# A change to a kernel

A Trainium2 kernel in raw Bass for eight cores. Each change is traced through the code before it is run; then its result is given, and at the end why.

## The inputs

From the reference program:

~~~python
D_MODEL = 1024
BATCH = 1
SEQ = 512
DEPTH = 2
CHUNK = 64
N_A_LAYERS = DEPTH // 2
N_B_LAYERS = DEPTH - N_A_LAYERS
D_FF = 2816
D_RNN = D_MODEL
LRU_BLOCKS = 4
LRU_BLOCK_W = D_RNN // LRU_BLOCKS
CONV_WIDTH = 4
LRU_C = 8.0
N_HEADS = 16
N_KV_HEADS = 2
HEAD_DIM = 64
Q_PER_KV = N_HEADS // N_KV_HEADS
WINDOW = 128
WINDOW_CHUNKS = WINDOW // CHUNK
BAND = WINDOW_CHUNKS * CHUNK
ROPE_THETA = 500000.0
ROPE_DIM = HEAD_DIM // 4
EPS = 1e-6
MASK_VALUE = -1e30
kernel_name = "yoco_rglru_swa_sink_macaron"
_drawn_inputs = setup_inputs
def setup_inputs(seed: int = 0) -> dict:
    key = jax.random.key(seed)
    ks = jax.random.split(key, 20)
    f32 = jnp.float32
    def nrm(k, shape, fan_in):
        return jax.random.normal(k, shape, f32) * (fan_in ** -0.5)
    def gain(k, shape):
        return 1.0 + 0.01 * jax.random.normal(k, shape, f32)
    a0 = jax.random.uniform(ks[10], (N_A_LAYERS, D_RNN), f32, 0.9, 0.999)
    return {
        "x": jax.random.normal(ks[0], (BATCH, SEQ, D_MODEL), f32),
        "ffn_norm": gain(ks[1], (DEPTH, 2, D_MODEL)),
        "ffn_w_gu": nrm(ks[2], (DEPTH, 2, D_MODEL, 2 * D_FF), D_MODEL),
        "ffn_w_down": nrm(ks[3], (DEPTH, 2, D_FF, D_MODEL), D_FF),
        "mix_norm": gain(ks[4], (DEPTH, D_MODEL)),
        "lru_w_in": nrm(ks[5], (N_A_LAYERS, D_MODEL, 2 * D_RNN), D_MODEL),
        "lru_conv_w": nrm(ks[6], (N_A_LAYERS, CONV_WIDTH, D_RNN), CONV_WIDTH),
        "lru_conv_b": 0.01 * jax.random.normal(ks[7], (N_A_LAYERS, D_RNN), f32),
        "lru_gate_w": nrm(ks[8], (N_A_LAYERS, 2, LRU_BLOCKS, LRU_BLOCK_W, LRU_BLOCK_W), LRU_BLOCK_W),
        "lru_gate_b": 0.01 * jax.random.normal(ks[9], (N_A_LAYERS, 2, D_RNN), f32),
        "lru_a_param": jnp.log(a0) - jnp.log1p(-a0),
        "lru_w_out": nrm(ks[11], (N_A_LAYERS, D_RNN, D_MODEL), D_RNN),
        "kv_norm": gain(ks[12], (D_MODEL,)),
        "w_kv": nrm(ks[13], (D_MODEL, 2 * N_KV_HEADS * HEAD_DIM), D_MODEL),
        "attn_w_q": nrm(ks[14], (N_B_LAYERS, D_MODEL, N_HEADS * HEAD_DIM), D_MODEL),
        "attn_sinks": 0.5 * jax.random.normal(ks[15], (N_B_LAYERS, N_HEADS), f32),
        "attn_w_o": nrm(ks[16], (N_B_LAYERS, N_HEADS * HEAD_DIM, D_MODEL), N_HEADS * HEAD_DIM),
        "final_norm": gain(ks[17], (D_MODEL,)),
    }
def setup_inputs(seed=0):
    import zlib
    import numpy as np
    out = dict(_drawn_inputs(seed))
    spreads = {}
    factors = {'ffn_norm': 6.748,
     'mix_norm': 8.0,
     'lru_conv_b': 3.726,
     'lru_gate_b': 8.0,
     'kv_norm': 31.914,
     'attn_sinks': 8.0,
     'final_norm': 32.96}
    for name, (base, spread) in spreads.items():
        noise = np.random.default_rng([zlib.crc32(name.encode()), seed]).standard_normal(out[name].shape)
        drawn = base * np.exp(spread * noise) if base else spread * noise
        out[name] = __import__('jax').numpy.asarray(drawn.astype(out[name].dtype))
    for name, factor in factors.items():
        out[name] = (out[name] * factor).astype(out[name].dtype)
    return out
~~~

## The kernel

This version passes the check below. Parts that the changes do not touch are left out, as marked.

~~~python
from contextlib import ExitStack
import numpy as np
import concourse.bass as bass
from concourse import mybir
F32 = mybir.dt.float32
F32R = mybir.dt.float32r
ALU = mybir.AluOpType
ACT = mybir.ActivationFunctionType
AX_X = mybir.AxisListType.X
CORES = 8
CHUNK_OF_CORE = (0, 7, 2, 5, 1, 6, 3, 4)
P = 128
S = 512
D = 1024
DT = D // P
F = 2816
FT = F // P
CHUNK = 64
BAND = 2 * CHUNK
OWN = S - CHUNK
# ... lines 21 to 28 left out
BLK = DT * P
HALF = BLK // 2
# ... lines 31 to 33 left out
PARTS = ((0, 6), (6, 8), (14, 8))
assert sum(n for _, n in PARTS) == FT
V_FFN, V_MIX, V_KV, V_FINAL, V_CONVW, V_CONVB, V_GATEB, V_A = 0, 32, 48, 56, 64, 96, 104, 120
V_SINK = 128
V_END = V_SINK + 8
T_ID, T_FOLD, T_KCOS, T_KSIN, T_QCOS, T_QSIN = 0, 128, 192, 208, 224, 240
T_RESET, T_MASK, T_END = 256, 264, 264 + 2 * BAND
# ... lines 41 to 49 stand in the diff
GU_BLOCKS = sum(CHUNK_BLOCKS)
FFN_BLOCKS = GU_BLOCKS + FT
KV_BLOCKS = 2
FFN = [OUT + DT, OUT + DT + FFN_BLOCKS]
# ... lines 54 to 59 left out
PROJ = [(OUT, DT, BAND, 1.0), (FFN[0] + GU_BLOCKS, FT, BAND, 0.5), (KV + KV_BLOCKS, FT, CHUNK, 0.5),
# ... lines 61 to 65 left out
GAINS = [(V_FFN + 8, BAND), (V_FFN + 16, CHUNK), (V_MIX + 8, CHUNK), (V_FFN + 24, CHUNK), (V_FINAL, CHUNK)]
SUMS = [2, 6, 10, 14, 16]
M_GATE, M_FFN, M_KV, M_Q = 0, (1, 2, 5), 3, 4
KV_STREAM = FFN[1] + 10
# ... lines 70 to 84 stand in the diff
def raw_places():
    windows = {(name, n): window for name, list_of in RAW_PLACES.items() for n, window in enumerate(list_of)}
    freed = {place: before for place, (before, _) in windows.items()}
    places = []
    for b in range(N_BLOCKS):
        free = [place for place, (before, until) in windows.items() if (before < 0 or before < b - LEAD) and b < until]
# ... lines 91 to 95 left out
LOADS = [sum(PLACE[n] == PLACE[b] for n in range(b + 1)) for b in range(N_BLOCKS)]
def chunk_ends(f):
    return {FFN[f] + sum(CHUNK_BLOCKS[:c + 1]) - 1: c for c in range(N_CHUNKS)}
def block_columns(b):
    for (_, n), at in zip(PARTS, DOWN1):
        if at <= b < at + DT:
            return n * P
    return BLK
def pieces(b):
    return [slice(0, HALF), slice(HALF, BLK)] if b == N_BLOCKS - 1 else [slice(0, block_columns(b))]
def rest_on_pool(b):
    return RING <= b < XB[2]
POOL_RESTS = {b: sum(rest_on_pool(n) for n in SPLITS if n < b) for b in SPLITS}
DVE_RESTS = {b: sum(not rest_on_pool(n) for n in SPLITS if n < b) for b in SPLITS}
# ... lines 110 to 113 left out
    half = ROPE // 2
    inv = np.power(np.float32(THETA), -np.arange(0, ROPE, 2, dtype=np.float32) / np.float32(ROPE)).astype(np.float32)
    for first, at in ((chunk - 1, T_KCOS), (chunk, T_QCOS)):
# ... lines 117 to 127 left out
def trunk_program(nc, x, params, weights, tables, out):
    with ExitStack() as ctx:
        def sb(name, shape, dt=F32, where=ctx):
            return where.enter_context(nc.sbuf_tensor(name, shape, dt))
        def sem(name):
            return ctx.enter_context(nc.semaphore(name))
        h = sb("h", [P, DT, S])
        raw_early = sb("raw_early", [P, RAW_EARLY, BLK])
        h_band = sb("h_band", [P, DT, BAND])
        rstd = sb("rstd", [P, S])
        sqsum = sb("sqsum", [P, S])
        sq = sb("sq", [P, 2, S])
        tmp = sb("tmp", [P, 4, S])
        tab = sb("tab", [P, T_END])
        vec = sb("vec", [P, V_END])
# ... lines 143 to 150 left out
        rs = sb("rs", [P, 8])
        with ExitStack() as part:
# ... lines 153 to 158 left out
            lru_x = sb("lru_x", [P, 4, S], where=part)
            band_g = sb("band_g", [P, DT, BAND], where=part)
            th = sb("th", [P, 2, S], where=part)
            lru_r = sb("lru_r", [P, 4, S], where=part)
            lru_i = sb("lru_i", [P, 4, S], where=part)
# ... lines 164 to 171 left out
        with ExitStack() as part:
# ... lines 173 to 175 left out
            silu_t = sb("silu_t", [P, 2, S], where=part)
            gu = sb("gu", [P, 2, 2, S], where=part)
            sqs = sb("sqs", [P, 2, BAND], where=part)
# ... lines 179 to 189 left out
        prob = gu[:, 1, :, :].rearrange("p a (u t) -> p a u t", t=BAND)
        prob_turned = silu_t[:, :, :].rearrange("p a (u t) -> p a u t", t=BAND)
        q_turned = po[:, 0:DT * CHUNK].rearrange("p (k t) -> p k t", t=CHUNK)
        gained = tmp[:, :, :].rearrange("p (n a) s -> p n (a s)", n=2).rearrange("p n (k t) -> p n k t", t=BAND)
        def raw(b):
# ... lines 195 to 199 left out
            if name == "last":
                return raw_last[:, :]
            if name.startswith("slot"):
# ... lines 203 to 209 stand in the diff
        hgv_hi, hgv_lo, actv_hi, actv_lo = (prefix(t) for t in (hg_hi, hg_lo, act_hi, act_lo))
        band_products = products[:, :].rearrange("p (k s) -> p k s", s=BAND)
        own_products = products[:, 0:FT * CHUNK].rearrange("p (k s) -> p k s", s=CHUNK)
# ... lines 213 to 219 stand in the diff
        asq = [tmp[:, 2 + t % 2, :] for t in range(DT)]
        k_turned = sqsum[:, :].rearrange("p (v a t) -> p v a t", v=KV_HEADS, a=2)
        raw_loaded = {place: sem("raw_loaded_" + place[0] + str(place[1])) for place in sorted(set(PLACE))}
# ... lines 223 to 231 left out
        w_used = sem("w_used")
# ... lines 233 to 240 left out
        hg_split = sem("hg_split")
# ... lines 242 to 244 left out
        band_copied = sem("band_copied")
        band_gained = sem("band_gained")
# ... lines 247 to 250 left out
        gate_drained = sem("gate_drained")
        lru_decay = sem("lru_decay")
        lru_starts = sem("lru_starts")
        lru_gated = sem("lru_gated")
        lru_m2 = sem("lru_m2")
# ... lines 256 to 261 stand in the diff
        proj_copied_a = sem("proj_copied_a")
        proj_copied_b = sem("proj_copied_b")
        proj_turned = sem("proj_turned")
# ... lines 265 to 271 left out
        rs_ready = sem("rs_ready")
# ... lines 273 to 304 left out
        def wait_taken(engine, b):
            if b in SPLITS:
                wait_rest(engine, b)
            else:
                engine.wait_ge(w_used, b + 1)
        def wait_left(engine, n):
            last = max(b for b in range(N_BLOCKS) if PLACE[b] == ("first", n))
            wait_taken(engine, last)
        def weight_rest(engine, unit, b, done):
            hi, lo = weight_slot(b)
            cols = slice(0, block_columns(b))
            engine.wait_ge(w_rounded, SPLITS.index(b) + 1)
# ... lines 317 to 324 left out
        def columns(tokens):
            return slice(S - tokens, S)
        @block.sync
        def _(sp):
            def load(b):
# ... lines 330 to 332 left out
                elif place == "act":
                    sp.wait_ge(w_used, LRU0)
                elif place == "prefix":
                    sp.wait_ge(hg_split, 2 * DT)
                    sp.wait_ge(band_copied, 1)
                elif place == "hg":
                    sp.wait_ge(w_used, XB[DT - 1] + 1)
                elif place.startswith("slot"):
                    sp.wait_ge(w_used, LAST_IN_SLOT[int(place[-1])] + 1)
                elif place == "last":
                    sp.wait_ge(y_product, len(Y_PIECES))
# ... lines 344 to 355 left out
        def _(pool):
# ... lines 357 to 359 left out
            def inverse_root(n):
                pool.wait_ge(ms_ready, n + 1)
                nc.gpsimd.tensor_tensor(rs[:, n:n + 1], mean_sq[:, n:n + 1], minus_half[:, :],
                                        ALU.pow).then_inc(rs_ready, 1)
# ... lines 364 to 373 left out
        def _(act):
            def round_weights(b):
                for n in split_behind(b):
                    if b >= 0:
                        act.wait_ge(w_used, b + 1)
                    cols = slice(0, block_columns(n))
                    act.wait_ge(raw_loaded[PLACE[n]], 16 * LOADS[n])
                    nc.scalar.activation(weight_slot(n)[0][:, cols], raw(n)[:, cols], ACT.Copy).then_inc(w_rounded, 1)
            def gain_head(gain, o):
                nc.scalar.activation(hgv_hi[:, o, :], h[:, o, :], ACT.Copy,
                                     scale=vec[:, gain + o:gain + o + 1]).then_inc(hg_rounded, 1)
            def square(norm, o):
                act.wait_ge(sq_summed, 9 * norm + o)
                nc.scalar.activation(sq[:, o % 2, :], h[:, o, :], ACT.Square).then_inc(squared, 1)
            def root(norm):
                act.wait_ge(rms_summed, norm + 1)
                nc.scalar.activation(rstd[:, :], bank[7][:, :], ACT.Sqrt, bias=eps[:, 0:1],
                                     scale=1.0 / D).then_inc(rooted, 1)
            act.dma_start(vec[:, :], params).then_inc(params_loaded, 16)
# ... lines 393 to 396 left out
            act.dma_start(tab[:, :], tables).then_inc(tables_loaded, 16)
            act.wait_ge(params_loaded, 16)
            for o in range(DT):
                act.wait_ge(x_loaded[o], 16)
                gain_head(V_FFN, o)
                if o == 0:
                    round_weights(-RING)
            round_weights(1 - RING)
            for o in range(DT):
                square(0, o)
                if o in (3, 7):
                    round_weights(2 + o // 4 - RING)
            act.wait_ge(consts_set, 2)
            root(0)
            for part, (first, tiles) in enumerate(PARTS):
                for t in range(tiles):
                    b = GU1[part] + 2 * t
                    n = first + t
                    act.wait_ge(drained, b + 1)
                    nc.scalar.activation(tmp[:, 1, :], tmp[:, 0, :], ACT.Silu).then_inc(silu_done, 1)
                    round_weights(b)
# ... lines 418 to 424 stand in the diff
                    b = DOWN1[part] + o
                    if part == len(PARTS) - 1:
                        act.wait_ge(drained, b + 1)
                        square(1, o)
                        gain_head(V_MIX, o)
                    round_weights(b)
            def first_tap(t):
                if t in (0, 2):
                    wait_left(act, t // 2)
                if t >= 4:
                    act.wait_ge(w_used, GATE[(t - 4) // 2] + 1)
                    act.wait_ge(lru_gated, t - 3)
                act.wait_ge(drained, LRU0 + t + 1)
                nc.scalar.activation(lru_x[:, t % 4, :], xpad[:, t % 2, 0:S], ACT.Identity,
                                     bias=vec[:, V_CONVB + t:V_CONVB + t + 1],
                                     scale=vec[:, V_CONVW + t:V_CONVW + t + 1]).then_inc(conv_first, 1)
            def gate(hb, n):
                g, t = n // 2, 2 * hb + n % 2
# ... lines 443 to 449 stand in the diff
                    act.wait_ge(gate_done, 3 * hb + n + 1)
                else:
                    act.wait_ge(w_used, GATE[hb] + 1)
                nc.scalar.activation((lru_i if g else lru_r)[:, t % 4, :], gate_bank(hb, n)[:, :], ACT.Tanh,
                                     bias=half_gate_b[:, 8 * g + t:8 * g + t + 1],
                                     scale=0.5).then_inc(gate_drained, 1)
            def decay(t):
                if t == 0:
                    wait_left(act, 3)
                if t >= 2:
                    act.wait_ge(lru_m2, t - 1)
# ... lines 461 to 466 stand in the diff
                decay(2 * hb)
                decay(2 * hb + 1)
            def roots_m2(hb):
                for t in (2 * hb, 2 * hb + 1):
                    act.wait_ge(lru_m2, t + 1)
                    nc.scalar.activation(m2[t], m2[t], ACT.Sqrt, scale=0.25).then_inc(lru_root, 1)
            nc.scalar.activation(warm[:, :], ones[:, 0:1], ACT.Sqrt)
            root(1)
            act.wait_ge(lru_const, LRU_CONST_STEPS)
            round_weights(XB[0])
# ... lines 477 to 489 stand in the diff
            gate(0, 2)
            gate(0, 3)
            roots_m2(0)
            first_tap(4)
            round_weights(XB[4])
            first_tap(5)
            round_weights(XB[5])
            gate(1, 0)
            gate(1, 1)
# ... lines 499 to 506 stand in the diff
            decays(2)
# ... lines 508 to 513 stand in the diff
            gate(3, 2)
            gate(3, 3)
            roots_m2(3)
            def projection_step(p, i):
                first, blocks, tokens, scale = PROJ[p]
                if i == A_END[p]:
                    act.wait_ge(w_used, first + i + 1)
                    nc.scalar.activation(po[:, 0:HALF], bank[4][:, :], ACT.Copy).then_inc(proj_copied_a, 1)
# ... lines 522 to 525 left out
            def squares(p, half):
                tokens = PROJ[p][2]
                tiles = slice(4 * half, 4 * half + 4)
                act.wait_ge(h_added, 2 * p + half + 1)
                nc.scalar.activation(stream_sq[:, tiles, 0:tokens], h_band[:, tiles, BAND - tokens:BAND],
                                     ACT.Square).then_inc(own_squared, 1)
            def ffn(f):
                p = (1, 2, 4)[f]
                ends = chunk_ends(f)
                def drain_gates(b):
                    c = ends[b]
                    cols = CHUNKS[c][1]
                    act.wait_ge(w_used, b + 1)
                    act.wait_ge(rs_ready, M_FFN[f] + 1)
                    column = rs[:, M_FFN[f]:M_FFN[f] + 1]
                    nc.scalar.activation(silu_t[:, c % 2, 0:cols], bank[2 * (c % 2)][:, 0:cols], ACT.Silu,
                                         scale=column).then_inc(g_drained, 1)
# ... lines 543 to 574 left out
            def attention():
# ... lines 576 to 599 left out
                act.wait_ge(w_used, Q + 4)
                nc.scalar.activation(q_tok[:, 0:HALF], bank[0][:, :], ACT.Copy).then_inc(q_drained, 1)
# ... lines 602 to 622 left out
            nc.scalar.activation(last_rstd[:, 0, :], bank[0][:, 0:CHUNK], ACT.Sqrt, bias=eps[:, 0:1],
                                 scale=1.0 / D).then_inc(rooted, 1)
# ... lines 625 to 628 left out
        def _(dve):
            def split_weights(b):
                for n in split_behind(b):
                    if not rest_on_pool(n):
                        weight_rest(dve, nc.vector, n, w_rest_dve)
            def add_square(norm, o):
                dve.wait_ge(squared, DT * norm + o + 1)
                dve.wait_ge(sq_summed, 9 * norm + o + 1)
                nc.vector.tensor_tensor(sqsum[:, :], sqsum[:, :], sq[:, o % 2, :], ALU.add).then_inc(sq_summed, 1)
            def gain_rest(norm, gain, o):
                dve.wait_ge(hg_rounded, DT * norm + o + 1)
                nc.vector.scalar_tensor_tensor(hgv_lo[:, o, :], h[:, o, :], vec[:, gain + o:gain + o + 1],
                                               hgv_hi[:, o, :].bitcast(F32), ALU.mult,
                                               ALU.subtract).then_inc(hg_split, 1)
# ... lines 643 to 646 left out
            def drain_scaled(dst, b, g):
                dve.wait_ge(w_used, b + 1)
# ... lines 649 to 654 left out
            def lru_constants():
# ... lines 656 to 674 left out
                lc_op(nc.vector.tensor_scalar(nsink[:, :], vec[:, V_SINK:V_SINK + 8], -1.0, None, ALU.mult))
                lc_op(nc.vector.tensor_scalar(half_gate_b[:, :], vec[:, V_GATEB:V_GATEB + 2 * DT], 0.5, None, ALU.mult))
# ... lines 677 to 679 left out
            for o in range(DT):
                gain_rest(0, V_FFN, o)
                if o == 0:
                    split_weights(-RING)
            split_weights(1 - RING)
            for o in range(DT):
                add_square(0, o)
                if o in (3, 7):
                    split_weights(2 + o // 4 - RING)
            invert(0)
            for part, (first, tiles) in enumerate(PARTS):
                for t in range(tiles):
                    b, n = GU1[part] + 2 * t, first + t
                    drain_scaled(tmp[:, 0, :], b, b)
                    split_weights(b)
                    drain_scaled(tmp[:, 2, :], b + 1, b + 1)
                    dve.wait_ge(silu_done, n + 1)
                    dve.wait_ge(drained, b + 2)
                    nc.vector.tensor_tensor(tmp[:, 3, :], tmp[:, 1, :], tmp[:, 2, :], ALU.mult).then_inc(act_product, 1)
                    split_weights(b + 1)
# ... lines 700 to 706 stand in the diff
                    nc.vector.memset(sqsum[:, :], 0.0).then_inc(sq_summed, 1)
                for o in range(DT):
                    b = DOWN1[part] + o
                    dve.wait_ge(w_used, b + 1)
                    nc.vector.scalar_tensor_tensor(h[:, o, :], bank[b % BANKS][:, :], 0.5, h[:, o, :], ALU.mult,
                                                   ALU.add).then_inc(drained, 1)
                    if last and o:
                        add_square(1, o - 1)
                        gain_rest(1, V_MIX, o - 1)
                    if not last:
                        split_weights(b)
            dve.wait_ge(drained, LRU0)
# ... lines 719 to 735 stand in the diff
                    dve.wait_ge(conv_done, t - 1)
                nc.vector.tensor_tensor(xpad[:, t % 2, CONV - 1:CONV - 1 + S], bank[2 + t % 2][:, :], rstd[:, :],
                                        ALU.mult).then_inc(drained, 1)
            def conv(t):
                dve.wait_ge(conv_first, t + 1)
                x_out = lru_x[:, t % 4, :]
                for k in range(1, CONV):
                    if k > 1:
                        dve.wait_ge(conv_step, (CONV - 2) * t + k - 1)
# ... lines 745 to 766 stand in the diff
                    dve.wait_ge(lru_root, t + 1)
                    dve.wait_ge(lru_gated, t + 1)
                    nc.vector.tensor_tensor(u, m2[t], u, ALU.mult).then_inc(lru_u, 1)
                    dve.wait_ge(lru_u, t + 1)
# ... lines 771 to 785 stand in the diff
            drain_conv_input(0)
            split_weights(XB[0])
            conv(0)
            drain_conv_input(1)
# ... lines 790 to 824 stand in the diff
                tiles = slice(4 * half, 4 * half + 4)
                dve.wait_ge(proj_turned, 2 * p + half + 1)
                nc.vector.scalar_tensor_tensor(
                    h_band[:, tiles, cols], bank[6 + half][:, 0:4 * tokens].rearrange("p (k t) -> p k t", t=tokens),
                    scale, h_band[:, tiles, cols], ALU.mult, ALU.add).then_inc(h_added, 1)
                gain, t = GAINS[p]
                dve.wait_ge(h_added, 2 * p + half + 1)
                nc.vector.tensor_tensor(
                    gained[:, 0, tiles, 0:t], h_band[:, tiles, BAND - t:BAND],
                    vec[:, gain + 4 * half:gain + 4 * half + 4].unsqueeze(2).broadcast_to([P, 4, t]),
                    ALU.mult).then_inc(h_gained, 1)
            def sum_squares(p, half):
# ... lines 837 to 839 left out
                nc.vector.tensor_reduce(sqs[:, half, 0:tokens], stream_sq[:, 4 * half:4 * half + 4, 0:tokens]
                                        .rearrange("p k t -> p t k"), AX_X, ALU.add).then_inc(own_summed, 1)
                if steps == 2:
                    dve.wait_ge(own_summed, SUMS[p] - 2 * steps + half * steps + 1)
                    nc.vector.tensor_scalar(sqd[:, half, :, :], sqs[:, half, tokens - CHUNK:tokens].unsqueeze(1)
                                            .broadcast_to([P, 2, CHUNK]), 1.0, None, ALU.mult).then_inc(own_summed, 1)
            def projection_step(p, i):
                first, blocks, tokens, scale = PROJ[p]
# ... lines 848 to 851 left out
            def projection_end(p):
                first, blocks, tokens, scale = PROJ[p]
                dve.wait_ge(w_used, first + blocks)
                nc.vector.tensor_scalar(po[:, HALF:D], bank[5][:, :], 1.0, None, ALU.mult).then_inc(proj_copied_b, 1)
# ... lines 856 to 859 left out
            def mean_square(n):
# ... lines 861 to 863 left out
                nc.vector.tensor_scalar(mean_sq[:, n:n + 1], bank[7][:, n:n + 1], 1.0 / D, EPS, ALU.mult,
                                        ALU.add).then_inc(ms_ready, 1)
            def rotate(heads, n_heads, cos, first, at=0):
# ... lines 867 to 875 left out
                dve.wait_ge(rope_step, first + 3)
                nc.vector.tensor_tensor(heads[:, :, 0:ROPE], a, b, ALU.add).then_inc(rope_step, 1)
                dve.wait_ge(rope_step, first + 4)
            def keys_and_values():
                dve.wait_ge(w_used, KV + KV_BLOCKS)
                dve.wait_ge(rs_ready, M_KV + 1)
                nc.vector.tensor_scalar(kv_tok[:, :, :, :].rearrange("p a v d -> p (a v d)"), bank[0][:, 0:2 * P],
                                        rs[:, M_KV:M_KV + 1], None, ALU.mult).then_inc(kv_drained, 1)
# ... lines 884 to 891 left out
            def ffn(f):
                p = (1, 2, 4)[f]
                ends = chunk_ends(f)
                def drain_chunk(b):
                    c = ends[b]
                    n, cols = N_CHUNKS * f + c, CHUNKS[c][1]
                    dve.wait_ge(w_used, b + 1)
                    dve.wait_ge(rs_ready, M_FFN[f] + 1)
# ... lines 900 to 937 left out
            def attention():
                def largest(i):
# ... lines 940 to 947 left out
                    nc.vector.tensor_tensor(arg, vec[:, V_SINK + 4 * i:V_SINK + 4 * i + 4], neg,
                                            ALU.add).then_inc(soft_step, 1)
                def normalize(i):
                    es, sums, den, inv = (stat[:, i, r, :] for r in range(3, 7))
                    dve.wait_ge(exped, i + 1)
                    nc.vector.tensor_tensor(den, sums, es, ALU.add).then_inc(norm_step, 1)
# ... lines 954 to 965 left out
                dve.wait_ge(w_used, Q + DT)
                dve.wait_ge(q_drained, 1)
                nc.vector.tensor_scalar(q_tok[:, HALF:D], bank[1][:, :], 1.0, None, ALU.mult).then_inc(q_drained, 1)
                rotate_queries(1)
                dve.wait_ge(rs_ready, 5)
# ... lines 971 to 991 left out
            for tiles in OUT_HALVES:
                nc.vector.tensor_tensor(gained[:, 1, tiles, 0:CHUNK], gained[:, 0, tiles, 0:CHUNK],
                                        last_rstd[:, 1, :].unsqueeze(1).broadcast_to([P, DT // 2, CHUNK]),
                                        ALU.mult).then_inc(out_ready, 1)
        @block.tensor
        def _(pe):
            ident = tab[:, T_ID:T_ID + P]
            fold = tab[:, T_FOLD:T_FOLD + CHUNK]
# ... lines 1000 to 1010 left out
            def ring_group(b, k_tiles, x_hi, x_lo, ready):
                if b >= BANKS:
                    pe.wait_ge(drained, b + 1 - BANKS)
                wait_rest(pe, b)
                group(weight_slot(b), bank[b % BANKS], k_tiles, x_hi, x_lo, ready, w_used)
            def sum_prefix_squares(norm):
                pe.wait_ge(sq_summed, 9 * (norm + 1))
# ... lines 1018 to 1029 stand in the diff
            def conv_inputs(t):
                pe.wait_ge(drained, LRU0 + t - 1)
                wait_rest(pe, XB[t])
                group(weight_slot(XB[t]), bank[2 + t % 2], DT, hgv_hi, hgv_lo,
                      (lambda k: pe.wait_ge(hg_split, DT + k + 1)) if t == 0 else None, w_used)
            def wait_loaded(b):
                pe.wait_ge(raw_loaded[PLACE[b]], 16 * LOADS[b])
            def gate_up_block(b, n_k, k0, x, dst, cols, ready):
                wait_loaded(b)
                for k in range(k0, k0 + n_k):
                    if ready is not None:
                        ready(k)
                    for n in range(2):
                        at = (2 * (k - k0) + n) * cols
                        mm = nc.tensor.matmul(dst[n * CHUNK:(n + 1) * CHUNK, 0:cols], x[:, k, :], raw(b)[:, at:at + cols],
                                              start=(k == 0), stop=(k == DT - 1))
                mm.then_inc(w_used, 1)
            def paired_block(b, k0, k_tiles, x, dst, ready):
                wait_loaded(b)
                for n in range(2):
# ... lines 1050 to 1052 left out
                    mm = nc.tensor.matmul(dst[n * CHUNK:(n + 1) * CHUNK, :], x[:, k0 + n, :],
                                          raw(b)[:, n * HALF:(n + 1) * HALF], start=(k0 == 0), stop=(k0 + 2 == k_tiles))
                mm.then_inc(w_used, 1)
            def whole_block(b, n_k, k0, k_tiles, x, banks, cols, ready):
                wait_loaded(b)
                groups = len(banks)
                for k in range(k0, k0 + n_k):
                    if ready is not None:
                        ready(k)
                    for n, dst in enumerate(banks):
                        at = ((k - k0) * groups + n) * cols
                        mm = nc.tensor.matmul(dst[:, 0:cols], x[:, k, :], raw(b)[:, at:at + cols], start=(k == 0),
                                              stop=(k == k_tiles - 1))
                mm.then_inc(w_used, 1)
            def key_value_block(n):
                wait_loaded(KV + n)
                for k in range(4 * n, 4 * n + 4):
                    at = (k - 4 * n) * 2 * P
                    mm = nc.tensor.matmul(bank[0][:, 0:2 * P], gained[:, 1, k, :], raw(KV + n)[:, at:at + 2 * P],
                                          start=(k == 0), stop=(k == DT - 1))
                mm.then_inc(w_used, 1)
            def gates(hb):
                wait_loaded(GATE[hb])
                pe.wait_ge(conv_done, 2 * hb + 2)
                for n in range(4):
                    g, ot = n // 2, n % 2
                    if hb == 3 and n < 2:
                        pe.wait_ge(drained, LRU0 + DT - 1 + n)
                    elif hb:
                        pe.wait_ge(gate_drained, 4 * (hb - 1) + n + 1)
                    for k in range(2):
                        at = g * 512 + k * 256 + ot * P
                        mm = nc.tensor.matmul(gate_bank(hb, n)[:, :], raw(GATE[hb])[:, at:at + P],
                                              lru_x[:, (2 * hb + k) % 4, :], start=(k == 0), stop=(k == 1))
                    mm.then_inc(gate_done if n < 3 else w_used, 1)
            def turn_gate(half):
                pe.wait_ge(gelu_done, half + 1)
                for k in range(4):
                    at = (4 * half + k) * P
                    mm = nc.tensor.transpose(bank[half][:, k * P:(k + 1) * P], gate_tok[:, at:at + P], ident)
                mm.then_inc(gate_turned, 1)
            def keep_clock(n):
                for _ in range(n):
                    nc.tensor.matmul(bank[5][:, 0:2 * BAND], ident, tab[:, T_MASK:T_END], start=True, stop=True)
            conv_inputs(0)
# ... lines 1098 to 1111 stand in the diff
            conv_inputs(4)
            conv_inputs(5)
            gates(1)
# ... lines 1115 to 1121 stand in the diff
                return nc.tensor.matmul(dst, src, fold, start=True, stop=True)
            def turn_projection(p, half):
                tokens = PROJ[p][2]
                pe.wait_ge((proj_copied_a, proj_copied_b)[half], p + 1)
                for k in range(4):
                    at = (4 * half + k) * P
                    mm = turn(bank[6 + half][:, k * tokens:(k + 1) * tokens], po[:, at:at + P], tokens)
                mm.then_inc(proj_turned, 1)
            def project(p, x, ready, after=None):
                first, blocks, tokens, scale = PROJ[p]
                for i, (half, k) in enumerate(HALVES[p]):
                    if tokens == BAND:
                        whole_block(first + i, 2, k, blocks, x, bank[4 + half:5 + half], HALF, ready)
                    else:
                        paired_block(first + i, k, blocks, x, bank[4 + half], ready)
                    if after is not None:
                        after(first + i)
                    if i == A_END[p] + (2 if blocks == FT else 1):
                        turn_projection(p, 0)
# ... lines 1141 to 1146 left out
            def ffn(f):
                p = (0, 1, 3)[f]
                tokens = BAND if f == 0 else CHUNK
# ... lines 1150 to 1204 left out
                project((1, 2, 4)[f], own_products if f else band_products,
                        lambda k: pe.wait_ge(products_ready, N_CHUNKS * f + k * P // S + 1), after_projection)
            def attention():
                def fold_queries(i):
                    pe.wait_ge(rope_step, 8 + 4 * i)
                    for k in range(4):
                        at = i * HALF + k * P
# ... lines 1212 to 1226 left out
                def values(i):
                    pe.wait_ge(probs_ready, i + 1)
                    for u in range(4):
                        mm = nc.tensor.transpose(bank[i][:, u * BAND:(u + 1) * BAND], prob[:, i, u, :], ident)
# ... lines 1231 to 1247 left out
                mask(1)
                fold_queries(1)
                scores(1)
                keep_clock(14)
                values(0)
                values(1)
            project(0, y_f32, lambda k: pe.wait_ge(y_product, k // 2 + 1))
            ffn(0)
            ffn(1)
            attention()
            project(3, own_o, lambda k: pe.wait_ge(o_ready, k // 4 + 1))
            ffn(2)
            turn_projection(4, 1)
            pe.wait_ge(own_summed, SUMS[-1])
# ... lines 1262 to 1265 left out
def weight_stream(inputs):
# ... lines 1267 to 1270 left out
    def put_rows(first, w):
# ... lines 1272 to 1274 left out
        stream[first:first + n] = flat.reshape(n, per, P, w.shape[1]).transpose(0, 2, 1, 3).reshape(n, P, BLK)
    def put_halves(first, w, order):
        for i, (half, k) in enumerate(order):
            part = w[k * P:(k + 2) * P, half * HALF:(half + 1) * HALF]
            stream[first + i] = part.reshape(2, P, HALF).transpose(1, 0, 2).reshape(P, BLK)
    w_gu, w_down = inputs["ffn_w_gu"].reshape(4, D, 2 * F), inputs["ffn_w_down"].reshape(4, F, D)
    for (first, tiles), gu, down in zip(PARTS, GU1, DOWN1):
        for n in range(2 * tiles):
            put_tile(gu + n, w_gu[0], (first + n // 2) * P + (F if n % 2 else 0))
# ... lines 1284 to 1289 left out
    for hb in range(4):
# ... lines 1291 to 1331 left out
~~~

## The check

Each version is built for the chip and then run in the instruction-level simulator with its race detector on. The run must end, and the outputs must be finite and agree with the reference within bounds. A version can fail by a data race, a semaphore race, a deadlock, NaN or inf, wrong values, a read of memory that it has not written, or a refusal by the build. The simulator fills memory that was never written with NaN and refuses most reads of bytes that still belong to an earlier tile. The race detector takes semaphore waits and drains, with what follows from them, as order. Queue order serves between TensorE's matmuls and transposes, except in the row-tile case below; on another engine it does not order a compute instruction's write after an earlier compute instruction's read, whatever the distance. It also counts as data races, when nothing orders them, two engines on one PSUM bank and 32-partition quadrant, reads included; two matmuls from different row tiles of one tiling mode into one bank and quadrant; and two Pool instructions in which different Q7 cores both read or both write the same 16 partitions, the cores being counted from each operand's start partition. A wait on an engine's compute instruction covers its earlier compute instructions. Most reads of SBUF or PSUM bytes last written under another tensor's name are refused, padding included.

## Change 1, to the kernel above

~~~diff
--- before.py
+++ after.py
@@ -41,9 +41,9 @@
 GU1 = [sum(2 * n + DT for _, n in PARTS[:i]) for i in range(len(PARTS))]
 DOWN1 = [GU1[i] + 2 * n for i, (_, n) in enumerate(PARTS)]
 LRU0 = DOWN1[-1] + DT
-XB = [LRU0 + n for n in (0, 1, 10, 11, 13, 14, 16, 17)]
-YB = [LRU0 + 2 + n for n in range(DT)]
-GATE = [LRU0 + n for n in (12, 15, 18, 19)]
+XB = [LRU0 + n for n in (0, 1, 2, 3, 5, 6, 8, 9)]
+YB = [LRU0 + 11 + n for n in range(DT)]
+GATE = [LRU0 + n for n in (4, 7, 10, 19)]
 OUT = GATE[-1] + 1
 CHUNKS = [(c * S, min(S, F - c * S)) for c in range(-(-F // S))]
 CHUNK_BLOCKS = [DT * 2 * n // BLK for _, n in CHUNKS]
@@ -70,15 +70,17 @@
 TURN_BEHIND = 4
 HALF_B_BEHIND = (0, 1, 0)
 LRU_CONST_STEPS = 27
+SQUARED_ON_DVE = (4, 5, 6, 7)
+DECAYS = [sum(2 if n in SQUARED_ON_DVE else 3 for n in range(t)) for t in range(DT + 1)]
 SPLITS = [*range(LRU0), *XB]
 W_SLOT = {b: n % RING for n, b in enumerate(SPLITS)}
-for late, same in ((6, 4), (7, 5)):
-    W_SLOT[XB[late]] = W_SLOT[XB[same]]
+for t in range(2, DT):
+    W_SLOT[XB[t]] = W_SLOT[XB[t - 2]]
 SPLIT_BEHIND = {b: max((n for n in SPLITS if n < b and W_SLOT[n] == W_SLOT[b]), default=b - RING) for b in SPLITS}
 LAST_IN_SLOT = [max(b for b in SPLITS if W_SLOT[b] == n) for n in range(RING)]
 LEAD = 9
 RAW_PLACES = {"early": [(-1, N_BLOCKS)] * RAW_EARLY, "more": [(-1, N_BLOCKS)] * 3,
-              "first": [(-1, until) for until in (LRU0 + 2, XB[3] + 1, LRU0 + 2, XB[3] + 1, XB[3] + 1, XB[5] + 1,
+              "first": [(-1, until) for until in (LRU0 + 2, XB[3] + 1, XB[3] + 1, XB[3] + 1, XB[3] + 1, XB[5] + 1,
                                                   XB[3] + 1, XB[5] + 1, LRU0 + 2)],
               "act": [(LRU0 - 1, N_BLOCKS)] * 8, "prefix": [(LRU0, N_BLOCKS)] * 4, "hg": [(XB[DT - 1], N_BLOCKS)] * 8,
               "last": [(OUT + 4, N_BLOCKS)]} | {"slot" + str(n): [(LAST_IN_SLOT[n], N_BLOCKS)] * 2 for n in range(RING)}
@@ -203,7 +205,7 @@
                 return raw_ring[:, int(name[-1]) + n * RING, :]
             return {"hg": raw_hg, "act": raw_act, "first": raw_first, "more": raw_more}[name][:, n, :]
         bank = [ctx.enter_context(nc.psum_tensor(f"bank{n}", [P, S], F32)) for n in range(8)]
-        Y_PIECES = tuple(slice(t, t + 2) for t in range(0, DT, 2))
+        Y_PIECES = (slice(0, 4), slice(4, 6), slice(6, 8))
         OUT_HALVES = (slice(0, DT // 2), slice(DT // 2, DT))
         def prefix(t):
             return t[:, :].rearrange("p (k s) -> p k s", k=DT)
@@ -213,7 +215,7 @@
         band_x = gained[:, 0, :, :]
         own_x = gained[:, 0, :, 0:CHUNK]
         own_o = own_products[:, 0:DT, :]
-        gate_tok = sq[:, :, :].rearrange("p a s -> p (a s)")
+        gate_tok = band_g[:, :, :].rearrange("p k t -> p (k t)")
         y_f32 = sq[:, :, :].rearrange("p a (t s) -> p (a t) s", s=BAND)
         stream_sq = sq[:, :, :].rearrange("p a s -> p (a s)").rearrange("p (k t) -> p k t", t=BAND)
         m2 = [tmp[:, t % 2, :] for t in range(DT)]
@@ -256,6 +258,8 @@
         lru_root = sem("lru_root")
         lru_u = sem("lru_u")
         lru_scanned = sem("lru_scanned")
+        lru_banded = sem("lru_banded")
+        lru_squared = sem("lru_squared")
         gelu_done = sem("gelu_done")
         gate_turned = sem("gate_turned")
         y_product = sem("y_product")
@@ -418,7 +422,7 @@
                     round_weights(b + 1)
                     act.wait_ge(act_product, n + 1)
                     nc.scalar.activation(actv_hi[:, t, :], tmp[:, 3, :], ACT.Copy).then_inc(act_rounded, 1)
-                    if n == 0:
+                    if n == PARTS[0][1]:
                         act.wait_ge(lru_const, 2)
                         nc.scalar.activation(lc[:, 2, :], lc[:, 1, :], ACT.Exp, scale=-1.0).then_inc(lru_const_exp, 1)
                 for o in range(DT):
@@ -443,7 +447,7 @@
                 if hb < 2 and n % 2 == 0:
                     wait_left(act, 4 + 2 * g + hb)
                 if t >= 4 and g == 0:
-                    act.wait_ge(y_product, (t - 4) // 2 + 1)
+                    act.wait_ge(lru_banded, t - 3)
                 elif t >= 4:
                     act.wait_ge(lru_scanned, t - 3)
                 if n < 3:
@@ -461,6 +465,8 @@
                 act.wait_ge(gate_drained, 4 * (t // 2) + t % 2 + 1)
                 r = lru_r[:, t % 4, :]
                 for dst, fn, row in ((th[:, t % 2, :], ACT.Tanh, 10), (asq[t], ACT.Exp, 3), (r, ACT.Exp, 11)):
+                    if row == 3 and t in SQUARED_ON_DVE:
+                        continue
                     nc.scalar.activation(dst, r, fn, bias=lc[:, row, t:t + 1],
                                          scale=lc[:, row, t:t + 1]).then_inc(lru_decay, 1)
             def decays(hb):
@@ -477,13 +483,10 @@
             first_tap(0)
             round_weights(XB[1])
             first_tap(1)
-            act.wait_ge(rs_ready, 1)
-            act.wait_ge(w_used, YB[-1] + 1)
-            for half in range(2):
-                nc.scalar.activation(gate_tok[:, half * S:(half + 1) * S], bank[half][:, :], ACT.Gelu_apprx_tanh,
-                                     scale=rs[:, 0:1]).then_inc(gelu_done, 1)
             first_tap(2)
+            round_weights(XB[2])
             first_tap(3)
+            round_weights(XB[3])
             gate(0, 0)
             gate(0, 1)
             decays(0)
@@ -499,8 +502,8 @@
             decays(1)
             gate(1, 2)
             gate(1, 3)
+            first_tap(6)
             roots_m2(1)
-            first_tap(6)
             first_tap(7)
             gate(2, 0)
             gate(2, 1)
@@ -508,6 +511,11 @@
             gate(2, 2)
             gate(2, 3)
             roots_m2(2)
+            act.wait_ge(rs_ready, 1)
+            act.wait_ge(w_used, YB[-1] + 1)
+            for half in range(2):
+                nc.scalar.activation(gate_tok[:, half * S:(half + 1) * S], bank[half][:, :], ACT.Gelu_apprx_tanh,
+                                     scale=rs[:, 0:1]).then_inc(gelu_done, 1)
             gate(3, 0)
             gate(3, 1)
             decays(3)
@@ -700,7 +708,7 @@
                     dve.wait_ge(act_rounded, n + 1)
                     nc.vector.tensor_tensor(actv_lo[:, t, :], tmp[:, 3, :], actv_hi[:, t, :].bitcast(F32),
                                             ALU.subtract).then_inc(act_split, 1)
-                    if n == 0:
+                    if n == PARTS[0][1]:
                         lru_constants()
                 last = part == len(PARTS) - 1
                 if last:
@@ -719,17 +727,16 @@
             nc.vector.tensor_scalar(h_band[:, :, :], h[:, :, columns(BAND)], 1.0, None, ALU.mult).then_inc(band_copied, 1)
             gain_rest(1, V_MIX, DT - 1)
             add_square(1, DT - 1)
-            wait_left(dve, 2)
-            dve.wait_ge(band_copied, 1)
-            nc.vector.tensor_tensor(band_g[:, :, :], h_band[:, :, :],
-                                    vec[:, V_MIX:V_MIX + DT].unsqueeze(2).broadcast_to([P, DT, BAND]),
-                                    ALU.mult).then_inc(band_gained, 1)
-            split_weights(DOWN1[-1] + DT - 2)
-            split_weights(DOWN1[-1] + DT - 1)
             dve.wait_ge(ms_summed, 1)
             nc.vector.tensor_scalar(mean_sq[:, 0:1], bank[6][:, 0:1], 1.0 / D, EPS, ALU.mult,
                                     ALU.add).then_inc(ms_ready, 1)
             invert(1)
+            def gain_band():
+                wait_left(dve, 2)
+                dve.wait_ge(band_copied, 1)
+                nc.vector.tensor_tensor(band_g[:, :, :], h_band[:, :, :],
+                                        vec[:, V_MIX:V_MIX + DT].unsqueeze(2).broadcast_to([P, DT, BAND]),
+                                        ALU.mult).then_inc(band_gained, 1)
             def drain_conv_input(t):
                 dve.wait_ge(w_used, XB[t] + 1)
                 if t >= 2:
@@ -745,22 +752,31 @@
                     nc.vector.scalar_tensor_tensor(
                         x_out, xpad[:, t % 2, k:k + S], vec[:, V_CONVW + 8 * k + t:V_CONVW + 8 * k + t + 1], x_out,
                         ALU.mult, ALU.add).then_inc(conv_step if k < CONV - 1 else conv_done, 1)
-            def recurrence_inputs(hb):
-                for t in (2 * hb, 2 * hb + 1):
-                    dve.wait_ge(lru_decay, 3 * t + 2)
-                    if t >= 2:
-                        dve.wait_ge(lru_u, t - 1)
-                    nc.vector.scalar_tensor_tensor(m2[t], asq[t], 1.0, th[:, t % 2, :], ALU.add,
-                                                   ALU.mult).then_inc(lru_m2, 1)
-                    dve.wait_ge(lru_decay, 3 * t + 3)
-                    starts = lru_r[:, t % 4, :].rearrange("p (c s) -> p c s", s=CHUNK)[:, :, 0]
-                    nc.vector.tensor_tensor(starts, starts, tab[:, T_RESET:T_RESET + S // CHUNK],
-                                            ALU.mult).then_inc(lru_starts, 1)
+            def recurrence_inputs(t):
+                if t >= 2:
+                    dve.wait_ge(lru_u, t - 1)
+                if t in SQUARED_ON_DVE:
+                    dve.wait_ge(lru_decay, DECAYS[t + 1])
+                    nc.vector.tensor_tensor(asq[t], lru_r[:, t % 4, :], lru_r[:, t % 4, :],
+                                            ALU.mult).then_inc(lru_squared, 1)
+                    dve.wait_ge(lru_squared, SQUARED_ON_DVE.index(t) + 1)
+                else:
+                    dve.wait_ge(lru_decay, DECAYS[t] + 2)
+                nc.vector.scalar_tensor_tensor(m2[t], asq[t], 1.0, th[:, t % 2, :], ALU.add,
+                                               ALU.mult).then_inc(lru_m2, 1)
+                dve.wait_ge(lru_decay, DECAYS[t + 1])
+                starts = lru_r[:, t % 4, :].rearrange("p (c s) -> p c s", s=CHUNK)[:, :, 0]
+                nc.vector.tensor_tensor(starts, starts, tab[:, T_RESET:T_RESET + S // CHUNK],
+                                        ALU.mult).then_inc(lru_starts, 1)
+            def gated_input(t):
+                dve.wait_ge(gate_drained, 4 * (t // 2) + 3 + t % 2)
+                nc.vector.scalar_tensor_tensor(lru_i[:, t % 4, :], lru_i[:, t % 4, :], 1.0, lru_x[:, t % 4, :],
+                                               ALU.add, ALU.mult).then_inc(lru_gated, 1)
             def gated_inputs(hb):
                 for t in (2 * hb, 2 * hb + 1):
-                    dve.wait_ge(gate_drained, 4 * hb + 3 + t % 2)
-                    nc.vector.scalar_tensor_tensor(lru_i[:, t % 4, :], lru_i[:, t % 4, :], 1.0, lru_x[:, t % 4, :],
-                                                   ALU.add, ALU.mult).then_inc(lru_gated, 1)
+                    recurrence_inputs(t)
+                for t in (2 * hb, 2 * hb + 1):
+                    gated_input(t)
             def scans(hb):
                 for t in (2 * hb, 2 * hb + 1):
                     u = lru_i[:, t % 4, :]
@@ -771,15 +787,18 @@
                     dve.wait_ge(lru_starts, t + 1)
                     nc.vector.tensor_tensor_scan(lru_r[:, t % 4, :], lru_r[:, t % 4, :], u, 0.0, ALU.mult,
                                                  ALU.add).then_inc(lru_scanned, 1)
+                    dve.wait_ge(lru_scanned, t + 1)
+                    nc.vector.tensor_scalar(y_f32[:, t, :], lru_r[:, t % 4, columns(BAND)], 1.0, None,
+                                            ALU.mult).then_inc(lru_banded, 1)
             def product(piece):
                 tiles = Y_PIECES[piece]
                 half = tiles.start // 4
                 at = (tiles.start - 4 * half) * BAND
                 dve.wait_ge(gate_turned, half + 1)
-                dve.wait_ge(lru_scanned, tiles.stop)
-                nc.vector.tensor_tensor(y_f32[:, tiles, :], lru_r[:, tiles.start % 4:tiles.start % 4 + 2, columns(BAND)],
-                                        bank[half][:, at:at + 2 * BAND].rearrange("p (k t) -> p k t", t=BAND),
-                                        ALU.mult).then_inc(y_product, 1)
+                dve.wait_ge(lru_banded, tiles.stop)
+                nc.vector.tensor_tensor(y_f32[:, tiles, :], y_f32[:, tiles, :],
+                                        bank[half][:, at:at + (tiles.stop - tiles.start) * BAND]
+                                        .rearrange("p (k t) -> p k t", t=BAND), ALU.mult).then_inc(y_product, 1)
             wait_left(dve, 8)
             nc.vector.memset(xpad[:, :, 0:CONV - 1], 0.0)
             dve.wait_ge(tables_loaded, 16)
@@ -790,35 +809,33 @@
             split_weights(XB[1])
             conv(1)
             drain_conv_input(2)
+            split_weights(XB[2])
             conv(2)
             drain_conv_input(3)
+            split_weights(XB[3])
             conv(3)
-            recurrence_inputs(0)
             gated_inputs(0)
             scans(0)
-            product(0)
             drain_conv_input(4)
             split_weights(XB[4])
             conv(4)
             drain_conv_input(5)
             split_weights(XB[5])
             conv(5)
-            recurrence_inputs(1)
             gated_inputs(1)
-            scans(1)
-            product(1)
             drain_conv_input(6)
             conv(6)
+            scans(1)
             drain_conv_input(7)
             conv(7)
-            recurrence_inputs(2)
+            gain_band()
             gated_inputs(2)
             scans(2)
+            gated_inputs(3)
+            product(0)
+            product(1)
+            scans(3)
             product(2)
-            recurrence_inputs(3)
-            gated_inputs(3)
-            scans(3)
-            product(3)
             def add_half(p, half):
                 first, blocks, tokens, scale = PROJ[p]
                 cols = slice(BAND - tokens, BAND)
@@ -1018,12 +1035,13 @@
                 nc.tensor.matmul(bank[7][:, :], ones[:, :], sqsum[:, :], start=True, stop=True
                                  ).then_inc(rms_summed, 1)
             pe.wait_ge(consts_set, 3)
+            def sum_between(k):
+                if k == DT // 2:
+                    sum_prefix_squares(0)
             for part, (first, tiles) in enumerate(PARTS):
                 for n in range(2 * tiles):
                     b = GU1[part] + n
-                    ring_group(b, DT, hgv_hi, hgv_lo, lambda k: pe.wait_ge(hg_split, k + 1))
-                    if b == 1:
-                        sum_prefix_squares(0)
+                    ring_group(b, DT, hgv_hi, hgv_lo, sum_between if b == 3 else lambda k: pe.wait_ge(hg_split, k + 1))
                 for o in range(DT):
                     b = DOWN1[part] + o
                     ring_group(b, tiles, actv_hi, actv_lo, lambda k: pe.wait_ge(act_split, first + k + 1))
@@ -1098,14 +1116,8 @@
             sum_prefix_squares(1)
             nc.tensor.matmul(bank[6][:, 0:1], sqsum[:, columns(BAND)], ones[:, 0:1], start=True, stop=True
                              ).then_inc(ms_summed, 1)
-            conv_inputs(1)
-            pe.wait_ge(band_gained, 1)
-            for k in range(DT):
-                whole_block(YB[k], 1, k, DT, band_g, bank[0:2], HALF, None)
-            conv_inputs(2)
-            turn_gate(0)
-            turn_gate(1)
-            conv_inputs(3)
+            for t in range(1, 4):
+                conv_inputs(t)
             pe.wait_ge(rooted, 2)
             pe.wait_ge(ms_ready, 1)
             gates(0)
@@ -1115,7 +1127,12 @@
             conv_inputs(6)
             conv_inputs(7)
             gates(2)
+            pe.wait_ge(band_gained, 1)
+            for k in range(DT):
+                whole_block(YB[k], 1, k, DT, band_g, bank[0:2], HALF, None)
             gates(3)
+            turn_gate(0)
+            turn_gate(1)
             def turn(dst, src, tokens):
                 if tokens == BAND:
                     return nc.tensor.transpose(dst, src, ident)
~~~

### Trace

Step 1, the hunks in order.
- XB, YB, GATE are renumbered: all eight conv-input blocks and the first three gate blocks now precede the eight gate-projection blocks.
- SQUARED_ON_DVE and DECAYS are new. W_SLOT now chains every XB[t] to XB[t-2]. The "first" window 2 grows to XB[3]+1.
- Y_PIECES goes from four pieces of two tiles to slices 0:4, 4:6, 6:8.
- gate_tok moves from sq to band_g.
- Semaphores lru_banded and lru_squared are added.
- ACT: the constants' Exp moves to n == 6; the lru_r gate waits on lru_banded; the square Exp is skipped for t 4..7; Gelu moves before gate(3, 0); round_weights(XB[2]) and (XB[3]) are added; first_tap(6) moves before roots_m2(1).
- DVE: lru_constants moves, band_g is built in gain_band after conv(7), two split_weights are dropped, recurrence_inputs and gated_inputs are reshaped, a band copy into y_f32 follows each scan, product changes, and the main order changes with three product calls instead of four.
- PE: the prefix sum moves inside block 3; YB blocks come between gates(2) and gates(3); the turns follow gates(3).

Step 2, numbering. PARTS give 12+8, 16+8, 16+8, so LRU0 = 68. XB = 68..71, 73, 74, 76, 77; GATE = 72, 75, 78, 87; YB = 79..86. PE issues conv 0..3 (68..71), gates(0) 72, conv 4, 5 (73, 74), gates(1) 75, conv 6, 7 (76, 77), gates(2) 78, YB 79..86, gates(3) 87. Each group raises w_used once, in number order, so the counts agree.

Step 3, weight slots. The calls from -RING to 3-RING suggest four slots. If RING is 4, XB[0] falls behind block 64 and XB[1] behind 65, and nothing falls behind 66 and 67; the two dropped split_weights calls then have nothing to do. XB[2] falls behind XB[0], and so on to XB[7] behind XB[5]. ACT and DVE both call their routine for XB[0]..XB[5]. All eight blocks are covered.

Step 4, could wait_left now stall ACT? first_tap(2) waits on "first" place 1, whose last block can be XB[3]. Its rounding is issued by `round_weights(XB[1])`, before first_tap(1), and its rest by DVE in `split_weights(XB[1])` before conv(1). gate(1, 0) waits on place 5, at most XB[5], rounded in round_weights(XB[3]). gain_band waits on place 2, at most XB[3], long taken by then. These waits can be met.

Step 5, gate_tok in band_g. Both hold 8 * 128 = 1024 floats per partition. Gelu overwrites what the YB matmuls read, but `act.wait_ge(w_used, YB[-1] + 1)` stands before it, and the count 87 is raised by the last YB matmul. band_g was written by gain_band before band_gained, which PE awaited. No race remains there.

Step 6, sq under y_f32. Does the band copy overwrite a square still being read? The last readers are add_square(1, 6) and (1, 7) on DVE, the same engine, so a semaphore is needed. PE waits for sq_summed 18 in sum_prefix_squares(1), ACT's root(1) waits for rms_summed, and the DVE path then runs through invert(1), whose body is left out. Also, conv and gate work awaiting `rooted` and `ms_ready` lies between; gates(0) on PE comes after `pe.wait_ge(rooted, 2)`, and DVE waits for its drained results before scan 0. That chain orders the copy.

Step 7, lru_r and lru_i reuse. For t = 4, gate g = 0 waits for lru_banded 1, raised after `y_f32[:, 0, :]` has been copied from lru_r[0]. For t = 7 it waits for 4. lru_i[t % 4] waits for lru_scanned t-3. The copy itself waits for lru_scanned t+1. Orders hold.

Step 8, decay counts. DECAYS = 0, 3, 6, 9, 12, 14, 16, 18, 20. For t = 4, ACT issues Tanh (13) and the lru_r Exp (14); DVE waits for 14, squares lru_r into asq[4], waits for lru_squared 1, and forms m2. The square reads lru_r before starts rewrites it, and lru_starts comes after the wait on lru_squared. asq[4] replaces asq[2], read at m2 number 3; decay(4) on ACT waits for lru_m2 3, and DVE's wait on its count passes that on. For t = 0..3 the wait DECAYS[t]+2 equals the former 3t+2.

Step 9, engine order between scans and taps. DVE's conv(6) precedes scans(1) and needs first_tap(6), which ACT issues before roots_m2(1). first_tap(6) needs lru_gated 3 and w_used 76, available from gated_inputs(1) and gates(1). scans(1) then needs the roots that follow. No cycle. conv(7) follows scans(1), and first_tap(7) needs only lru_gated 4.

Step 10, the YB part. DVE raises band_gained after conv(7), needing nothing from PE beyond block 77; PE waits for it after block 78. Gelu on ACT waits for 87, then gate(3, 0) follows; PE's gates(3) needs gate_drained only from gates(2), already issued on ACT. turn_gate comes after gates(3), and DVE reaches product(0) after gated_inputs(3), which needs no turn. This order progresses. gate_bank's mapping is left out, so its banks are not judged.

Step 11, prefix sum inside block 3. sum_between drops the hg_split waits, but block 0 already waited for each up to 8 on the same queue. Its bank 7 is separate from open bank 3.

Step 12, the products. product(0): tiles 0..3, half 0, 512 columns of bank 0, lru_banded 4. product(1): tiles 4, 5, half 1, at 0. product(2): tiles 6, 7, half 1, at 256, lru_banded 8. Shapes agree; one PSUM input and one SBUF input. Each call raises y_product by 1, so the total is 3. SP's `len(Y_PIECES)` follows to 3. Who else waits on y_product? The former ACT wait is replaced. PE's consumer is unchanged: `project(0, y_f32, lambda k: pe.wait_ge(y_product, k // 2 + 1))`.

Step 13, run that consumer. PROJ[0] has eight blocks on BAND tokens, so each goes through `whole_block(first + i, 2, k, ...)`, which calls ready(k) and ready(k+1). k = 0, 1 wait for 1; k = 2, 3 for 2; k = 4, 5 for 3; k = 6, 7 wait for 4. The contraction must reach k = 7, as `stop=(k == k_tiles - 1)` and tiles 6, 7 of y demand. product(3) was removed along with its increment, and no printed line raises y_product elsewhere. The fourth count never comes. PE stops there, and DVE and ACT then stop on w_used for the projection. k = 2, 3 merely wait longer than needed; the earlier counts give no wrong read, since each threshold is at or above the piece that holds the tile.

Step 14, weighing. The starvation at k = 6 is certain on every schedule, and the race candidates examined before it close on printed waits. The forecast is a hang: PE waits for y_product 4 while only three increments exist.

Verdict before the run: it deadlocks (chance of passing: 3 in 100).

### Result

The version deadlocked.

~~~text
DeadlockException: Deadlock detected!
simulate(): machine quiescent with 29 timeline(s) still parked — deadlock:
  core 0 I-1340: parked on SemWait { wait: SyncWait { sync_type: semaphore, id: 166, ant_name: Some("w_used"), wait_mode: sem_ge_imm, wait_value: Some(94), wait_reg: None }, receive_overhead_ns: 8 }
  core 0 I-2090: parked on SemWait { wait: SyncWait { sync_type: semaphore, id: 200, ant_name: Some("proj_turned"), wait_mode: sem_ge_imm, wait_value: Some(1), wait_reg: None }, receive_overhead_ns: 7 }
[cut]
~~~

## Trying a fix

Step 13 found this: three `product` calls cannot meet the wait for 4. ACT's parked `w_used` 94 and DVE's `proj_turned` 1 follow; PE's line is likely in the cut. The consumer must map k pairs to counts 1, 1, 2, 3, keeping three pieces.

~~~diff
--- before.py
+++ after.py
@@ -1269,5 +1269,5 @@
                 values(0)
                 values(1)
-            project(0, y_f32, lambda k: pe.wait_ge(y_product, k // 2 + 1))
+            project(0, y_f32, lambda k: pe.wait_ge(y_product, max(1, k // 2)))
             ffn(0)
             ffn(1)
~~~

Tiles 0 to 3 now wait for count 1, tiles 4 and 5 for 2, tiles 6 and 7 for 3, each the piece that writes them. The first projection matmuls may start before `scans(3)`, but `product(0)` follows `gated_inputs(3)`, which waits for all sixteen gate drains, so banks 4 and 5 are free of gates. A fault in a left-out line, hidden by the hang, remains the main risk. Chance of passing: 85 in 100.

The patched version passed the check.

The run confirms that the new thresholds end the hang; no chip run was made. The patch cures the fault: each tile waits for the piece that writes it, with no extra order and no overlap or part of the change given up. The producer is another place: four pieces of two tiles and a fourth `product` call would bring the total back to 4, and SP's `len(Y_PIECES)` wait would follow. That the parked lines are ACT's and DVE's is read from their wait values. No hunk was tested alone.

## Why change 1 failed

The deciding rule comes from the code: a wait for a count above the total of all increments never opens, whatever the schedule. Before the change, four pieces of two tiles each raised the count once, so the highest threshold of `k // 2 + 1` equalled the total. A chip would hang too; the Trainium skill's page "Debugging Trainium Hangs" lists unsatisfiable semaphore waits as a cause (not run).

The trace in hindsight. The forecast of a hang was right, and by the real cause. Steps 12 and 13 decided it.

Step 9 is false in "first_tap(7) needs only lru_gated 4": the code also waits for `w_used` 76 and for `drained` 76, which `drain_conv_input(7)` raises on DVE before `conv(7)`, so no cycle follows.

Step 13 is false in "DVE and ACT then stop on w_used" where it speaks of DVE: the message's other parked wait is for `proj_turned`, which the printed DVE code awaits in `add_half`.

Steps 3, 6 and 11 lean on left-out values or bodies (RING, `invert`, BANKS). The patched version passes with the reordering intact, which settles the doubts there and in step 10 for the checker.

To carry over. When a change regroups the pieces a producer signals, recompute every consumer's threshold formula at its last index against the new total, and check each lower threshold against the piece that holds the tile.
